# A change to a kernel

A Trainium2 kernel in raw Bass. Each change is traced through the code before it is run; then its result is given, and at the end why.

## The inputs

From the reference program:

~~~python
D_MODEL = 1024
BATCH = 1
SEQ = 256
DEPTH = 1
MEM_LEN = 256
HEAD_DIM = 64
MIX_WIDTH = D_MODEL
DA_WIDTH = MIX_WIDTH // 2
SB_WIDTH = MIX_WIDTH - DA_WIDTH
DA_HEADS = DA_WIDTH // (2 * HEAD_DIM)
DA_V = 2 * HEAD_DIM
SB_HEADS = SB_WIDTH // HEAD_DIM
DA_Q_COLS = DA_HEADS * 2 * HEAD_DIM
DA_K_COLS = DA_HEADS * 2 * HEAD_DIM
DA_V_COLS = DA_HEADS * DA_V
SB_COLS = SB_HEADS * HEAD_DIM
IN_COLS = DA_Q_COLS + DA_K_COLS + DA_V_COLS + 3 * SB_COLS
ROT_DIM = HEAD_DIM // 4
ROPE_THETA = 500000.0
X_HEADS = 4
X_HEAD_DIM = D_MODEL // X_HEADS
D_FF = 4 * D_MODEL
Q_BLOCK = 128
EPS = 1e-6
ROPE_THETA_2 = 10000.0
NORM_EPS = 1e-6
NEG = -1e30
NSA_HEADS = 12
NSA_KV_GROUPS = 3
NSA_HPG = NSA_HEADS // NSA_KV_GROUPS
CMP_BLOCK = 32
CMP_STRIDE = 16
CMP_HIDDEN = 256
SLC_BLOCK = 64
SLC_TOPK = 16
WIN_SIZE = 512
SLC_Q_BLOCK = 64
WIN_Q_BLOCK = 128
DIL_PAIRS = ((128, 1), (512, 4), (2048, 16))
DIL_GROUPS = len(DIL_PAIRS)
DIL_HPG = 4
DIL_HEADS = DIL_GROUPS * DIL_HPG
def setup_inputs(seed=0):
    out = dict(first_inputs(seed))
    for name, value in second_inputs(seed + 1).items():
        if name != "x":
            out[name + "_2"] = value
    return out
def setup_inputs(seed=0):
    import zlib
    import numpy as np
    out = dict(_drawn_inputs(seed))
    spreads = {}
    factors = {'lambda_k1': 3.127,
     'lambda_q2': 3.306,
     'g_subln': 4.834,
     'g_cross': 8.0,
     'g_mem': 8.0,
     'g_mlp': 3.211,
     'norm1_g_2': 7.557,
     'q_norm_a_2': 8.0,
     'k_norm_cmp_2': 8.0,
     'k_norm_slc_2': 8.0,
     'k_norm_win_2': 8.0,
     'cmp_k_pos_2': 5.913,
     'q_norm_b_2': 8.0,
     'k_norm_b_2': 8.0,
     'norm2_g_2': 8.825,
     'cmp_v_pos_2': 6.064}
    for name, (base, spread) in spreads.items():
        noise = np.random.default_rng([zlib.crc32(name.encode()), seed]).standard_normal(out[name].shape)
        drawn = base * np.exp(spread * noise) if base else spread * noise
        out[name] = __import__('jax').numpy.asarray(drawn.astype(out[name].dtype))
    for name, factor in factors.items():
        out[name] = (out[name] * factor).astype(out[name].dtype)
    return out
~~~

## The kernel

This version passes the check below. Parts that the changes do not touch are left out, as marked.

~~~python
import math
from contextlib import ExitStack
import numpy as np
import concourse.bass as bass
from concourse import mybir
D = 1024
S = 256
P = 128
NT = S // P
KT = D // P
HD = 64
EPS = 1e-6
# ... lines 13 to 20 left out
C_ID, C_TRI, C_ONE = 0, 128, 256
# ... lines 22 to 25 left out
C_SMALL = 644
C_CAUS, C_STR, C_DIL = 644, 772, 900
C_ALL = C_DIL + 3 * 384
# ... lines 29 to 56 left out
def build(nc, a, out):
# ... lines 58 to 60 left out
    with ctx:
        def sb(name, shape, dt=f32):
            return ctx.enter_context(nc.sbuf_tensor(name, shape, dt))
        def sem(name):
            return ctx.enter_context(nc.semaphore(name))
        RAW = [sb(f"raw{i}", [P, 2048]) for i in range(3)]
        HI = [sb(f"w_hi{i}", [P, 4096], f32r) for i in range(2)]
        LO = [sb(f"w_lo{i}", [P, 4096], f32r) for i in range(2)]
        XH = [sb(f"x_hi{i}", [P, 2048], f32r) for i in range(2)]
        XL = [sb(f"x_lo{i}", [P, 2048], f32r) for i in range(2)]
        xn = sb("xn", [P, NT, D])
        h = sb("h", [P, NT, D])
        gbuf = [sb(f"gain{i}", [P, D]) for i in range(2)]
        cst = sb("cst", [P, C_SMALL])
        mbf = sb("mbf", [P, P + C_ALL - C_SMALL], bf16)
        AR = sb("arena", [P, 16712])
        ST = sb("small", [P, 1710])
# ... lines 78 to 80 left out
        def small(n):
            st_at[0] += n
            assert st_at[0] <= 1710, st_at[0]
            return ST[:, st_at[0] - n:st_at[0]]
        def bank(b, n=1):
            return PS[:, 512 * b:512 * (b + n)]
        ident = cst[:, C_ID:C_ID + P]
        tri = cst[:, C_TRI:C_TRI + P]
        negones = cst[:, C_ONE:C_ONE + P]
        identb = mbf[:, 0:P]
        def maskb(col, n):
            return mbf[:, P + col - C_SMALL:P + col - C_SMALL + n]
        u_qa, u_ka, u_va, u_vs = (AR[:, 1024 * i:1024 * i + 1024].rearrange("p (t c) -> p t c", t=NT)
                                  for i in range(4))
        qaT, kaT, qsT, ksT = (AR[:, 4096 + 1024 * i:5120 + 1024 * i] for i in range(4))
# ... lines 96 to 101 stand in the diff
        comb1 = AR[:, 15872:16384]
        sq1 = AR[:, 12288:13312]
        qxT = AR[:, 0:2048]
        u2 = AR[:, 0:2 * GM].rearrange("p (t c) -> p t c", t=NT)
        qT = AR[:, 8520:10056]
        kT = AR[:, 10056:11592]
        qbT = AR[:, 11592:13128]
        kbT = AR[:, 13128:14664]
        kdup = [AR[:, 11592:12360], AR[:, 12360:13128]]
        cdup = AR[:, 13128:14664]
        kc2 = AR[:, 11592:13128]
        AT = AR[:, 13128:14568]
# ... lines 114 to 122 left out
        sqb = xn[:, :, :].rearrange("p t c -> p (t c)")[:, 0:1536]
        eps = small(1)
        marks = small(40)
        ss_n, y0_n, nr_n = small(14), small(14), small(14)
        t_nr1, t_nr2 = small(48), small(48)
        rstd_n = small(14)
        r45 = small(2)
        rB, diag = AR[:, 15688:15944], AR[:, 15944:16200]
        den, nmx = small(160), small(160)
        coef = small(4)
        lamv = AR[:, 14848:15104]
        lamp = AR[:, 15104:15232]
# ... lines 135 to 140 stand in the diff
        ang = small(32)
        rn = small(32)
        scs = small(32)
        rp = AR[:, 14336:14848]
        gq = small(6 * 64)
        T1, T2 = gbuf[1][:, 256:384], gbuf[1][:, 384:512]
        ss_h, y0_h, rs_h = small(24), small(24), small(24)
        pe2 = small(32)
        vecs = small(128)
        w2sb = sb("w2sb", [P, 2, 2, 64])
        sgn = small(72)
        smax = small(24)
# ... lines 153 to 162 left out
        scb = gbuf[1][:, 512:872]
        raw_loaded = [sem(f"raw_loaded{i}") for i in range(3)]
        x_loaded, mem_loaded, cst_loaded = sem("x_loaded"), sem("mem_loaded"), sem("cst_loaded")
        msk_loaded, misc_loaded = sem("msk_loaded"), sem("misc_loaded")
        gain_loaded = [sem(f"gain_loaded{i}") for i in range(7)]
        out_stored = sem("out_stored")
# ... lines 169 to 174 stand in the diff
        evac_done = sem("evac_done")
        tb_done = sem("tb_done")
        tb_hi = sem("tb_hi")
        tb_evac = sem("tb_evac")
        xn_ready = sem("xn_ready")
        norm_sq = sem("norm_sq")
        norm_used = sem("norm_used")
        src_ready = sem("src_ready")
        masks_ready = sem("masks_ready")
        rope_arg = sem("rope_arg")
# ... lines 185 to 212 left out
        rb_done, rb_taken = sem("rb_done"), sem("rb_taken")
# ... lines 214 to 217 left out
        strips, halves = [], []
# ... lines 219 to 223 left out
        def row_strip(parts, x, k0, first=False, last=False, mode="acc"):
# ... lines 225 to 250 left out
        MLP1 = len(strips)
# ... lines 252 to 362 left out
        def den_of(n):
            u = units[n]
            if u["kind"] == "dil":
# ... lines 366 to 369 left out
        def z_bank(j):
            return bank(4 + 2 * (j % 2), 2).rearrange("p (h x) -> p h x", h=2)[:, :, 0:384]
        def wide(x):
            return x.rearrange("p (h x) -> p h x", h=2)
        def scores_of(n):
# ... lines 375 to 381 stand in the diff
            v = v if len(v.shape) == 1 else v[0]
            return v.partition_broadcast(P)
        def raw_wait(eng, n):
            eng.wait_ge(raw_loaded[n % 3], 16 * (n // 3 + 1))
# ... lines 386 to 394 stand in the diff
            misc.append((gsub, a["g_subln"][0].partition_broadcast(P)))
            for n, name in enumerate(("q_norm_a_2", "k_norm_slc_2", "k_norm_win_2", "q_norm_b_2",
# ... lines 397 to 402 left out
            misc.insert(0, (posi[:, :], a["positions"][0].rearrange("(t p) -> p t", p=P)))
            gains_at = {18: 2, 26: 3, 36: 4, 38: 5, half_of[IN2 + 13][0]: 6}
# ... lines 405 to 411 stand in the diff
                if n in gains_at:
                    g = gains_at[n]
                    sp.wait_ge(norm_used, g - 1)
                    if g == 6:
                        sp.wait_ge(gates_in, 2)
                    sp.dma_start(gbuf[g % 2][:, :], gain_src(g)).then_inc(gain_loaded[g], 16)
                if n >= 3:
                    if n - 3 < 2:
                        sp.wait_ge(lo_first, n - 2)
                    if n - 3 == 0:
                        sp.wait_ge(lo_done, 1)
                    elif n - 3 == 1:
                        pass
                    elif n - 3 == RAW_W1:
                        sp.wait_ge(raw_used, 1)
# ... lines 427 to 438 stand in the diff
            for b in range(4):
                t, c = b // 2, slice(512 * (b % 2), 512 * (b % 2) + 512)
                sp.wait_ge(res_done, b + 1)
                sp.dma_start(out[0, P * t:P * t + P, c], h[:, t, c]).then_inc(out_stored, 16)
            sp.wait_ge(out_stored, 64)
        @block.gpsimd
        def _(pool):
            for s in range(NS):
# ... lines 447 to 459 left out
                for q, n in enumerate(half_of[s]):
# ... lines 461 to 463 left out
                    for i, (c0, c1) in enumerate(parts):
                        pool.wait_ge(hi_done, 3 * s + 2 * q + i + 1)
                        for d0 in range(c0, c1, 512):
                            d1 = min(d0 + 512, c1)
                            x = nc.gpsimd.tensor_tensor(LO[s % 2][:, 2048 * q + d0:2048 * q + d1], RAW[n % 3][:, d0:d1],
                                                        HI[s % 2][:, 2048 * q + d0:2048 * q + d1].bitcast(f32),
                                                        ALU.subtract)
                        if i == len(parts) - 1:
                            x.then_inc(lo_done, 1)
        @block.scalar
        def _(act):
            chain = [0]
            def link(ins):
                chain[0] += 1
# ... lines 478 to 485 stand in the diff
                                              accum_out=ss_n[:, 2 * i + t:2 * i + t + 1]))
                c = slice(2 * i, 2 * i + 2)
                link(nc.scalar.activation(nr_n[:, c], ss_n[:, c], ACT.Ln, scale=1.0 / D, bias=eps))
                nc.scalar.activation(y0_n[:, c], nr_n[:, c], ACT.Exp, scale=-0.5).then_inc(norm_sq, 1)
            strip_n = [0]
            def hi(s, part=None):
                assert s == strip_n[0]
                strip_n[0] += part != 0
                if s >= 2 and part != 1:
                    act.wait_ge(strip_done, s - 1)
                for q, n in enumerate(half_of[s]):
                    if part is not None and q != part:
                        continue
                    raw_wait(act, n)
                    for c0, c1 in pieces(q, halves[n][1]):
                        nc.scalar.activation(HI[s % 2][:, 2048 * q + c0:2048 * q + c1], RAW[n % 3][:, c0:c1],
                                             ACT.Copy).then_inc(hi_done, 1)
            tb = [0]
            fill = [0]
            def fill_hi():
                buf, done = FILLS[fill[0]]
                act.wait_ge(strip_done, done)
                for b in range(4):
                    t, kh = b // 2, b % 2
                    act.wait_ge(tb_done, tb[0] + 1)
                    dst = XH[buf][:, 1024 * kh:1024 * kh + 1024].rearrange("p (k u) -> p k u", u=S)
                    src = bank(4 + tb[0] % 4).rearrange("p (k u) -> p k u", u=P)
                    nc.scalar.activation(dst[:, :, P * t:P * t + P], src, ACT.Copy).then_inc(tb_hi, 1)
                    tb[0] += 1
                fill[0] += 1
            def exps(n):
# ... lines 517 to 523 left out
                for i in range(last + 1):
                    c = slice(u["w"] * i, u["w"] * i + u["w"])
                    x = nc.scalar.activation(u["pr"][n % 2][:, c], sc[:, i // per, i % per, :], ACT.Exp,
                                             bias=nm[:, i // per, i % per:i % per + 1],
                                             accum_out=dn[:, i // per, i % per:i % per + 1])
                    if i == last:
# ... lines 530 to 544 stand in the diff
            nc.scalar.activation(scs, ang, ACT.Sin).then_inc(rope_sin, 1)
# ... lines 546 to 552 stand in the diff
            hi(7)
            for n in range(U_X):
                exps(n)
                if n >= 4:
                    hi(8, n - 4)
            for half in range(2):
                if half == 0:
                    hi(9, 0)
                js = (2 * half, 2 * half + 1)
# ... lines 562 to 570 left out
                if half == 0:
                    act.wait_ge(sub_sq, 1)
                    link(nc.scalar.activation(y0_s, ss_s, ACT.Ln, scale=1.0 / P, bias=eps))
                    nc.scalar.activation(y0_s, y0_s, ACT.Exp, scale=-0.5).then_inc(sub_y0, 1)
# ... lines 575 to 597 left out
            def mlp(base, a0, abuf, before):
                for i in range(2, 16):
                    hi(base + i)
                    for j in range(8):
                        if up_strip(0, j) == i - 2:
                            act.wait_ge(sq_ready, a0 + j + 1)
                            act.wait_ge(strip_done, down_strip(base, j - 2) + 1 if j >= 2 else before)
                            c = slice(1024 * (j % 2), 1024 * (j % 2) + 1024)
                            nc.scalar.activation(XH[abuf][:, c], act_q, ACT.Copy).then_inc(a_hi, 1)
# ... lines 607 to 615 left out
            def head_stats(i, col, heads):
# ... lines 617 to 623 left out
                nc.scalar.activation(y0_h[:, 0:m], y0_h[:, 0:m], ACT.Exp, scale=-0.5).then_inc(hn_y0, 1)
            hi(IN2 + 3)
            act.wait_ge(evac_done, strips[IN2 + 1]["evac"])
# ... lines 627 to 629 left out
            act.wait_ge(evac_done, strips[IN2 + 3]["evac"])
# ... lines 631 to 634 left out
            nc.scalar.activation(sgn, sgn, ACT.Exp, scale=-1.0).then_inc(sg_exp, 1)
# ... lines 636 to 640 left out
            nc.scalar.activation(y0_h[0:15, 0:3], y0_h[0:15, 0:3], ACT.Exp, scale=-0.5).then_inc(kc_y0, 1)
            act.wait_ge(evac_done, strips[IN2 + 5]["evac"])
            head_stats(3, QB, 12)
            hi(IN2 + 8)
            act.wait_ge(evac_done, strips[IN2 + 6]["evac"])
# ... lines 646 to 679 left out
        def _(dve):
# ... lines 681 to 684 left out
            def link(ins):
                chain[0] += 1
                ins.then_inc(dve_step, 1)
                dve.wait_ge(dve_step, chain[0])
            def signal(sm, n):
                cell = marks[:, marked[0]:marked[0] + 1]
                marked[0] += 1
                assert marked[0] <= marks.shape[1]
                V.tensor_copy(cell, eps).then_inc(sm, n)
            def newton(r, ss, y0, width):
                n = ss.shape[1]
                p = ss.shape[0]
                m, q = t_nr1[0:p, 0:n], t_nr2[0:p, 0:n]
                V.tensor_scalar(m, ss, 1.0 / width, EPS, ALU.mult, ALU.add).then_inc(dve_step, 1)
                chain[0] += 1
                link(V.scalar_tensor_tensor(q, y0, -0.5, y0, ALU.mult, ALU.mult))
                link(V.tensor_tensor(q, q, m, ALU.mult))
                link(V.scalar_tensor_tensor(r, q, 1.5, y0, ALU.add, ALU.mult))
            def bc(ap, shape):
# ... lines 704 to 721 stand in the diff
                for b in range(4):
                    t, kh = b // 2, b % 2
                    dve.wait_ge(tb_hi, 4 * fill[0] + b + 1)
                    c = slice(1024 * kh, 1024 * kh + 1024)
                    dst = XL[buf][:, c].rearrange("p (k u) -> p k u", u=S)[:, :, P * t:P * t + P]
                    sub = XH[buf][:, c].bitcast(f32).rearrange("p (k u) -> p k u", u=S)[:, :, P * t:P * t + P]
                    src = bank(4 + tb[0] % 4).rearrange("p (k u) -> p k u", u=P)
                    V.tensor_tensor(dst, src, sub, ALU.subtract).then_inc(tb_evac, 1)
                    tb[0] += 1
                fill[0] += 1
            def tb_take(fn, last=None):
                dve.wait_ge(tb_done, tb[0] + 1)
# ... lines 734 to 740 stand in the diff
                if d["mode"] == "tok":
                    src = src.rearrange("p (t c) -> p t c", t=NT)[:, :, 0:d["w"]]
                if rows is not None:
                    V.tensor_tensor(dst, src, bc(rows.unsqueeze(2), [P, NT, d["w"]]), ALU.mult).then_inc(evac_done, 1)
                elif rb:
                    V.scalar_tensor_tensor(dst.rearrange("p (c u) -> p c u", u=S),
                                           src.rearrange("p (c u) -> p c u", u=S), scale,
                                           bc(rB.unsqueeze(1), [P, 4, S]), ALU.mult, ALU.mult).then_inc(evac_done, 1)
                elif scale is None:
                    V.tensor_copy(dst, src).then_inc(evac_done, 1)
                else:
                    V.tensor_scalar(dst, src, scale, None, ALU.mult).then_inc(evac_done, 1)
                dve.wait_ge(evac_done, d["evac"])
            def bank_wait(r, b):
                if b < 3:
                    dve.wait_ge(bank_done, 3 * r + b + 1)
                else:
                    dve.wait_ge(strip_done, BANKED[r] + 1)
            def residual(s, gain):
                r = BANKED.index(s)
                for b in range(4):
                    t, c = b // 2, slice(512 * (b % 2), 512 * (b % 2) + 512)
                    bank_wait(r, b)
                    x = V.tensor_tensor(h[:, t, c], h[:, t, c], bank(b), ALU.add)
# ... lines 765 to 768 left out
                    if b == 0 and s in GAIN_OF:
                        dve.wait_ge(gain_loaded[GAIN_OF[s]], 16)
                    V.tensor_tensor(xn[:, t, c], h[:, t, c], gain[:, c], ALU.mult).then_inc(xn_ready, 1)
                if gain is not None:
                    signal(evac_done, 1)
                    signal(src_ready, 1)
# ... lines 775 to 781 stand in the diff
                    x.then_inc(diag_ready, 1)
                bcasts[0] += 1
                dve.wait_ge(rb_done, bcasts[0])
                V.tensor_scalar(rB, dst[:, 0:S], -1.0, None, ALU.mult).then_inc(rb_taken, 1)
# ... lines 786 to 809 stand in the diff
            inv = cst[:, C_INV:C_INV + 8]
            base = rp[:, 0:32].rearrange("p (s t f) -> p s t f", s=2, t=NT)
# ... lines 812 to 822 left out
            V.tensor_scalar(ang, ang, PI_LOW, -PI_LOW, ALU.min, ALU.max).then_inc(rope_arg, 1)
            link(V.tensor_tensor(lamp, lamv[:, 0:128], lamv[:, 128:256], ALU.mult))
            V.tensor_reduce(lams, lamp.rearrange("p (a c) -> p a c", a=2), AX.X, ALU.add).then_inc(lam_arg, 1)
            def rope1(u):
# ... lines 827 to 836 left out
                link(V.tensor_tensor(x1, tmp[0], tmp[1], ALU.subtract))
                V.tensor_tensor(x2, tmp[2], tmp[3], ALU.add).then_inc(qk_ready, 1)
            evac(1, u_ka, rows=rstd_n[:, 0:2])
            dve.wait_ge(rope_sin, 1)
            rope1(u_qa)
            dve.wait_ge(qk_ready, 1)
# ... lines 843 to 854 stand in the diff
                    if i < n1:
                        u = units[i]
                        dve.wait_ge(sc_done, i + 1)
                        V.tensor_reduce(den_of(i)[1], scores_of(i), AX.X, ALU.max, negate=True).then_inc(mx_done, 1)
                    if n0 <= i - 1 < n1:
# ... lines 860 to 862 left out
                        V.tensor_copy(units[i - 1]["pr"][2 + (i - 1) % 2], bank(6)).then_inc(pt_done, 1)
# ... lines 864 to 867 left out
            def post_diff(n, u):
# ... lines 869 to 872 left out
                o = bank(7)[:, 0:P * k].rearrange("p (s c) -> p s c", c=P)
# ... lines 874 to 877 left out
                wv = w.rearrange("p (c h d) -> p h c d", c=2, d=P)
                y = xn[:, u["t"], P * u["hs"][0]:P * u["hs"][0] + P * nh].rearrange("p (h d) -> p h d", d=P)
# ... lines 880 to 889 stand in the diff
            link(V.tensor_scalar(nlam, nlam, -LAM_INIT, None, ALU.add))
            unit_loop(0, U_X, post_diff, hook_diff)
            def sub_norm():
                ya = xn[:, :, 0:512]
# ... lines 894 to 896 left out
                newton(rs_s, ss_s, y0_s, P)
# ... lines 898 to 901 left out
            for half in range(2):
                for j in (2 * half, 2 * half + 1):
                    dve.wait_ge(z_ln, j + 1)
                    V.scalar_tensor_tensor(wide(sbz[j % 2]), z_bank(j), 0.0, wide(sbz[j % 2]),
# ... lines 906 to 912 stand in the diff
            fill_lo()
            residual(11, gbuf[0])
            signal(norm_used, 1)
            fill_lo()
            row_scale(2)
            broadcast_rstd(2, bank(7))
            evac(12, qxT[:, 0:1024], 0.0625, rb=True)
            evac(13, qxT[:, 1024:2048], 0.0625, rb=True)
            def post_cross(n, u):
                k = 2
                link(V.reciprocal(coef[:, 0:k].rearrange("p (r s) -> p r s", r=2), den_of(n)[0]))
                o = bank(7).rearrange("p (s c) -> p s c", c=256)
# ... lines 925 to 935 left out
            def activate(j, done, a0, abuf, i=None):
                def at(count, per_turn):
                    return count if i is None else i * per_turn + count
                dve.wait_ge(strip_done, at(done, 4))
                V.scalar_tensor_tensor(act_q.rearrange("p (c u) -> p c u", u=S),
                                       bank(4 + 2 * (j % 2), 2).rearrange("p (c u) -> p c u", u=S), 0.0,
                                       bc(rB.unsqueeze(1), [P, 4, S]), ALU.max, ALU.mult).then_inc(up_evac, 1)
# ... lines 943 to 948 left out
                V.tensor_tensor(XL[abuf][:, c], act_q, XH[abuf][:, c].bitcast(f32), ALU.subtract).then_inc(a_lo, 1)
                dve.wait_ge(a_lo, at(n, 2))
            def mlp(base, a0, abuf):
                for j in (0, 1):
                    activate(j, up_strip(base, j) + 1, a0, abuf)
                if base == MLP1:
                    dve.wait_ge(gain_loaded[4], 16)
                    dve.wait_ge(gain_loaded[5], 16)
# ... lines 957 to 1021 left out
            for b in range(3):
                dve.wait_ge(tb_done, tb[0] + 1)
                src = bank(4 + tb[0] % 4)
                link(V.tensor_copy(kc2[0:64, 512 * b:512 * b + 512], src[0:64, :]))
                V.tensor_copy(kc2[64:128, 512 * b:512 * b + 512].rearrange("p (g u) -> p g u", u=S)[:, :, 0:S - 1],
                              src[64:128, :].rearrange("p (g u) -> p g u", u=S)[:, :, 1:S]).then_inc(tb_evac, 1)
# ... lines 1028 to 1043 left out
            dve.wait_ge(tb_done, tb[0] + 1)
# ... lines 1045 to 1062 left out
            dve.wait_ge(tb_done, tb[0] + 1)
# ... lines 1064 to 1096 left out
            dve.wait_ge(tb_done, tb[0] + 1)
# ... lines 1098 to 1117 left out
            V.tensor_tensor(s3, s3, bc(smax.unsqueeze(2), [P, 24, CMP_N]), ALU.subtract).then_inc(cs_arg, 1)
# ... lines 1119 to 1132 left out
            for b in range(3):
# ... lines 1134 to 1136 left out
                else:
                    dve.wait_ge(tb_done, tb[0] + 1)
                    src = bank(4 + tb[0] % 4)
                    link(V.tensor_copy(xn[:, t, c:768], src[:, 0:768 - c]))
                    V.tensor_copy(xn[:, t + 1, 0:c + 512 - 768], src[:, 768 - c:512]).then_inc(tb_evac, 1)
# ... lines 1142 to 1163 left out
            def post_dil(n, u):
                k = len(u["segs"])
                c = 512 + 64 * u["hs"][0]
                V.tensor_copy(u2[:, u["t"], c:c + 64 * k].rearrange("p (s r c) -> p r s c", r=2, c=64),
                              bank(7)[:, 0:64 * k].rearrange("p (r s c) -> p r s c", r=2, c=64)).then_inc(post_done, 1)
            gate_cols = [QB, QB + 512, QB + 1024, QA]
            def gate_evac(g):
                s = IN2 + 9 + g
                dve.wait_ge(strip_done, s + 1)
# ... lines 1173 to 1175 left out
                dve.wait_ge(evac_done, strips[s]["evac"])
# ... lines 1177 to 1183 left out
            def dilation_max():
# ... lines 1185 to 1187 left out
                V.tensor_tensor(lse, lse, bc(d8v[0].unsqueeze(2), [P, NT, 3, 4]), ALU.subtract).then_inc(dl_arg, 1)
# ... lines 1189 to 1213 left out
            for b in range(4):
# ... lines 1215 to 1220 left out
                V.tensor_tensor(xn[:, t, c], xn[:, t, c], gb, ALU.add).then_inc(xn_ready, 1)
# ... lines 1222 to 1230 left out
        def _(pe):
            T = nc.tensor
# ... lines 1233 to 1248 left out
            def steps_of(s):
                m = strips[s]["mode"]
                outer = NT if m == "tok" else 4
                inner = 4 if m in ("acc", "down", "mixed") else KT
                return [(o, k) for o in range(outer) for k in range(inner)]
            def strip(s, first=0, last=None, fill_waits={}, i=None):
                def at(count, per_turn):
                    return count if i is None else i * per_turn + count
                steps = steps_of(s)
# ... lines 1258 to 1260 left out
                hi_, lo_ = HI[s % 2], LO[s % 2]
                xh, xl = XH[d["x"]], XL[d["x"]]
                if first == 0:
                    pe.wait_ge(lo_done, at(los(half_of[s][0]), 8))
# ... lines 1265 to 1272 left out
                        pe.wait_ge(a_lo, at(a_n[0], 2))
                b0 = 4 + 2 * (d["j"] % 2) if m == "up" else d.get("pair", 0)
# ... lines 1275 to 1286 stand in the diff
                        x = three(bank(b0 + o)[:, 0:w], xh[:, x0:x0 + P], xl[:, x0:x0 + P],
                                  hi_[:, c:c + w], lo_[:, c:c + w], k == 0, k == KT - 1, False)
                    elif m in ("T", "up"):
                        c = 2048 * (k // 4) + w * (k % 4) + P * o
                        dst = PS[:, 512 * b0 + S * o:512 * b0 + S * o + S]
                        x = three(dst, xh[:, S * k:S * k + S], xl[:, S * k:S * k + S],
                                  hi_[:, c:c + P], lo_[:, c:c + P], k == 0, k == KT - 1, True)
                    else:
                        t, n = o // 2, o % 2
                        c = 1024 * k + 512 * n
                        x0 = S * (d["k0"] + k) + P * t
# ... lines 1298 to 1306 left out
                if last == len(steps):
                    x.then_inc(strip_done, 1)
# ... lines 1309 to 1314 left out
            def fill(k, posts={}):
                for b in range(4):
                    if b in posts:
                        pe.wait_ge(post_done, posts[b])
                    t, kh = b // 2, b % 2
                    pe.wait_ge(xn_ready, 4 * fills[0] + b + 1)
                    dst = tb_bank()
                    for q in range(4):
                        c = P * (4 * kh + q)
                        last = T.transpose(dst[:, P * q:P * q + P], xn[:, t, c:c + P], ident)
                    last.then_inc(tb_done, 1)
                fills[0] += 1
            def broadcast_rstd(dst):
                bcasts[0] += 1
                pe.wait_ge(diag_ready, 2 * bcasts[0])
                T.matmul(dst[:, 0:S], negones, diag, start=True, stop=True).then_inc(rb_done, 1)
            def head_T(src, n_pairs):
                for b in range(n_pairs // 2):
                    dst = tb_bank()
                    for q in range(4):
                        pair, t = 2 * b + q // 2, q % 2
                        last = T.transpose(dst[:, P * q:P * q + P], src(pair, t), ident)
                    last.then_inc(tb_done, 1)
            def unit_loop(n0, n1, hook):
                for i in range(n0, n1 + 2):
                    if i < n1:
# ... lines 1341 to 1350 left out
                        for k in range(per):
                            for r in range(2):
                                qk = u["segs"][per * r + k]["qk"]
                                for x, (q, kk) in enumerate(qk):
                                    first = mask is None and k == 0 and x == 0
                                    last = T.matmul(sc[:, r, k, :], q, kk, start=first, stop=x == len(qk) - 1,
                                                    skip_group_check=True)
# ... lines 1358 to 1381 left out
            def row_strips(s):
                strip(s, fill_waits={0: tb[0] - 3, 8: tb[0] - 1})
                pe.wait_ge(tb_evac, tb[0])
                strip(s + 1)
            def mlp_products(s0, s1):
                strip(s0)
                broadcast_rstd(bank(0))
                strip(s0 + 1)
                pe.wait_ge(rb_taken, bcasts[0])
                strip(s0 + 2)
                with pe.Fori(0, MLP_TURNS) as i:
                    for s in range(s0 + 3, s0 + 7):
                        strip(s, i=i)
# ... lines 1395 to 1409 stand in the diff
            strip(4)
# ... lines 1411 to 1423 stand in the diff
                if j >= 2:
                    pe.wait_ge(z_at, j - 1)
                b = z_bank(j)
                for hh in range(2):
                    T.matmul(b[:, hh, :].rearrange("p (s c) -> p s c", c=P)[:, 0:3:2, :], identb,
                             maskb(C_STR, P).unsqueeze(1).broadcast_to([P, 2, P]), start=True, stop=False,
                             skip_group_check=True)
                for kt in range(2):
                    for hh in range(2):
                        r = slice(64 * hh, 64 * hh + 64)
                        last = T.matmul(b[:, hh, 256 * kt:256 * kt + S - P * kt],
# ... lines 1435 to 1437 left out
            def z_sums(j):
                pe.wait_ge(z_sp, j + 1)
                b, sp = z_bank(j), sbz[j % 2]
                for hh in range(2):
                    T.matmul(b[:, hh, :], tri, sp[:, 384 * hh:384 * hh + 384], start=False, stop=True,
                             skip_group_check=True)
# ... lines 1444 to 1459 left out
            for half in range(2):
# ... lines 1461 to 1466 left out
                pe.wait_ge(evac_done, strips[7]["evac"])
# ... lines 1468 to 1476 left out
            pe.wait_ge(evac_done, strips[13]["evac"])
# ... lines 1478 to 1485 left out
            strip(IN2, fill_waits={0: tb[0] - 2, 8: tb[0]})
# ... lines 1487 to 1490 left out
            T.transpose(dst[:, 0:32], vecs[0:32, :], ident[0:32, 0:32]).then_inc(tb_done, 1)
# ... lines 1492 to 1500 left out
            raw_wait(pe, RAW_W1)
# ... lines 1502 to 1510 left out
            last.then_inc(tb_done, 1)
# ... lines 1512 to 1516 left out
            last.then_inc(tb_done, 1)
# ... lines 1518 to 1527 left out
            last.then_inc(tb_done, 1)
# ... lines 1529 to 1536 left out
            last.then_inc(tb_done, 1)
# ... lines 1538 to 1545 left out
            last.then_inc(tb_done, 1)
            strip(IN2 + 8)
            pe.wait_ge(pc_ready, 1)
            for lo4, hi4 in ((0, 4), (4, 6)):
# ... lines 1550 to 1552 left out
                last.then_inc(tb_done, 1)
# ... lines 1554 to 1556 left out
            for b, dst in enumerate(dsts):
# ... lines 1558 to 1560 left out
                last.then_inc(tb_done, 1)
# ... lines 1562 to 1567 left out
            def hook2(i):
                k = i - U_A
                if k == 0:
                    pe.wait_ge(evac_done, strips[IN2 + 10]["evac"])
# ... lines 1572 to 1581 left out
            fill(9)
            pe.wait_ge(tb_evac, tb[0])
            mlp_products(MLP2, NS)
def _pieces():
# ... lines 1586 to 1589 left out
        p = math.floor(rest / q) * q
        out.append(p)
        rest -= p
# ... lines 1593 to 1599 stand in the diff
        "cmp_k_pos_2", "cmp_k_w1_2", "cmp_k_w2_2", "cmp_v_pos_2", "cmp_v_w1_2", "cmp_v_w2_2",
        "q_norm_b_2", "k_norm_b_2", "w_o_a_2", "w_o_b_2", "w_out_2", "norm2_g_2", "w_up_2", "w_down_2"]
def kernel(**inputs):
    import numpy as _np
    import concourse.bacc as _bacc
    from concourse import mybir as _mybir
    from concourse.bass_utils import run_bass_kernel_spmd as _run
    nc = _bacc.Bacc("TRN2", target_bir_lowering=False, num_devices=1, dynamic_dma_scratch_size=1024)
    arrays, aps = {}, {}
    for name in _INS:
# ... lines 1610 to 1615 stand in the diff
    build(nc, aps, out)
    r = _run(nc, [arrays], core_ids=[0])
    return r.results[0]["out"]
~~~

## The check

Each version is built for the chip and then run in the instruction-level simulator with its race detector on. The run must end, and the outputs must be finite and agree with the reference within bounds. A version can fail by a data race, a semaphore race, a deadlock, NaN or inf, wrong values, a read of memory that it has not written, or a refusal by the build. The simulator fills memory that was never written with NaN and refuses most reads of bytes that still belong to an earlier tile.

## Change 1, to the kernel above

~~~diff
--- before.py
+++ after.py
@@ -96,6 +96,9 @@
         kmT = AR[:, 8192:10240]
         vm = AR[:, 10240:12288].rearrange("p (t c) -> p t c", t=NT)
         memx = vm
+        xT, memT = AR[:, 5120:7168], AR[:, 12288:14336]
+        msk = AR[:, 8192:8192 + C_ALL - C_SMALL]
+        rBm = AR[:, 1536:1792]
         pr1 = [AR[:, 12288 + 512 * i:12800 + 512 * i] for i in range(4)]
         sbz = [AR[:, 0:768], AR[:, 14336:15104]]
         sba = [AR[:, 768:1536], AR[:, 15104:15872]]
@@ -135,6 +138,7 @@
         lams = small(2)
         lame = small(2)
         nlam = small(1)
+        gT = small(2 * KT)
         gsub = small(128)
         ss_s, y0_s, rs_s = small(8), small(8), small(8)
         posf = small(2)
@@ -169,6 +173,9 @@
         hi_done = sem("hi_done")
         lo_done = sem("lo_done")
         lo_first = sem("lo_first")
+        raw_first, gT_loaded, memT_loaded = sem("raw_first"), sem("gT_loaded"), sem("memT_loaded")
+        xT_loaded = [sem("xT_loaded0"), sem("xT_loaded1")]
+        split_hi, split_lo = sem("split_hi"), sem("split_lo")
         w1_loaded = sem("w1_loaded")
         raw_used = sem("raw_used")
         strip_done = sem("strip_done")
@@ -375,7 +382,7 @@
             half = bank(4 - 2 * (n % 2), 2).rearrange("p (r x) -> p r x", r=2)[:, :, 0:256]
             return half.rearrange("p r (s w) -> p r s w", w=units[n]["w"])
         NORMS = ["g_mix", "g_mem", "g_cross", "g_mlp", "g_final", "norm1_g_2", "norm2_g_2"]
-        FILLS = [(0, 0), (1, 0), (0, 6), (1, 10), (0, 12), (1, 14), (1, MLP1 + 14),
+        FILLS = [(0, 6), (1, 10), (0, 12), (1, 14), (1, MLP1 + 14),
                  (0, MLP1 + 16), (1, IN2 + 13), (0, IN2 + 15)]
         def gain_src(g):
             v = a[NORMS[g]]
@@ -386,9 +393,8 @@
         block = ctx.enter_context(nc.Block())
         @block.sync
         def _(sp):
-            sp.dma_start(h[:, :, :], a["x"].rearrange("o (t p) d -> p (o t) d", p=P)).then_inc(x_loaded, 16)
-            sp.dma_start(gbuf[0][:, :], gain_src(0)).then_inc(gain_loaded[0], 16)
-            sp.dma_start(cst[:, :], a["cst"][:, 0:C_SMALL]).then_inc(cst_loaded, 16)
+            sp.dma_start(gT, a["gT"]).then_inc(gT_loaded, 16)
+            sp.dma_start(xT[:, 0:1024], a["xT"][:, 0:1024]).then_inc(xT_loaded[0], 16)
             misc = []
             for n, name in enumerate(("lambda_q1", "lambda_q2", "lambda_k1", "lambda_k2")):
                 misc.append((lamv[:, 64 * n:64 * n + 64], a[name][0].partition_broadcast(P)))
@@ -405,7 +411,7 @@
             for n, (src, size, s) in enumerate(halves):
                 if n in W1_AT:
                     sp.wait_ge(norm_used, 4)
-                    sp.wait_ge(tb_done, 32)
+                    sp.wait_ge(tb_done, 24)
                     for dst, kv, k0, nk in W1_PARTS[2 * W1_AT.index(n):2 * W1_AT.index(n) + 2]:
                         src1 = a[kv][0].rearrange("(k p) n -> p k n", p=P)[:, k0:k0 + nk, :]
                         sp.dma_start(dst, src1).then_inc(w1_loaded, 16)
@@ -427,12 +433,20 @@
                     else:
                         sp.wait_ge(lo_done, los(n - 3))
                 dst = RAW[n % 3][:, 0:size].rearrange("p (k n) -> p k n", k=src.shape[1])
+                if n == 0:
+                    sp.dma_start(dst[:, 0:2, :], src[:, 0:2, :]).then_inc(raw_first, 16)
+                    sp.dma_start(xT[:, 1024:2048], a["xT"][:, 1024:2048]).then_inc(xT_loaded[1], 16)
+                    dst, src = dst[:, 2:4, :], src[:, 2:4, :]
                 sp.dma_start(dst, src).then_inc(raw_loaded[n % 3], 16)
+                if n == 2:
+                    sp.dma_start(h[:, :, :], a["x"].rearrange("o (t p) d -> p (o t) d", p=P)).then_inc(x_loaded, 16)
                 if n == 3:
+                    sp.dma_start(cst[:, :], a["cst"][:, 0:C_SMALL]).then_inc(cst_loaded, 16)
+                    sp.dma_start(memT, a["memT"]).then_inc(memT_loaded, 16)
+                if n == 4:
                     sp.dma_start(memx, a["mem"].rearrange("o (t p) d -> p (o t) d", p=P)).then_inc(mem_loaded, 16)
-                    sp.dma_start(gbuf[1][:, :], gain_src(1)).then_inc(gain_loaded[1], 16)
-                if n == 4:
-                    sp.dma_start(AR[:, 0:C_ALL - C_SMALL], a["cst"][:, C_SMALL:C_ALL]).then_inc(msk_loaded, 16)
+                if n == 5:
+                    sp.dma_start(msk, a["cst"][:, C_SMALL:C_ALL]).then_inc(msk_loaded, 16)
                 with nc.allow_non_contiguous_dma(reason="one position per partition"):
                     for small_dst, small_src in misc[6 * (n - 5):6 * (n - 4)] if 5 <= n <= 7 else []:
                         sp.dma_start(small_dst, small_src).then_inc(misc_loaded, 16)
@@ -478,8 +492,6 @@
                 ins.then_inc(act_step, 1)
                 act.wait_ge(act_step, chain[0])
             def norm_stats(i, src):
-                if i == 1:
-                    act.wait_ge(norm_used, i)
                 junk = AR[:, 4096:5120] if i == 0 else sq_junk
                 for t in range(NT):
                     link(nc.scalar.activation(xn[:, t, :] if i == 1 else junk, src[:, t, :], ACT.Square,
@@ -530,15 +542,31 @@
                         x.then_inc(ex_done, 1)
             act.wait_ge(rope_arg, 1)
             nc.scalar.activation(lame[:, 0:1], eps, ACT.Copy)
-            fill_hi()
-            hi(0)
+            def split(buf, src, k0):
+                for k in range(k0, k0 + 4):
+                    c = slice(S * k, S * k + S)
+                    nc.scalar.activation(XH[buf][:, c], src[:, c], ACT.Copy,
+                                         scale=gT[:, KT * buf + k:KT * buf + k + 1]).then_inc(split_hi, 1)
+            act.wait_ge(gT_loaded, 16)
+            act.wait_ge(xT_loaded[0], 16)
+            split(0, xT, 0)
+            act.wait_ge(raw_first, 16)
+            nc.scalar.activation(HI[0][:, 0:1024], RAW[0][:, 0:1024], ACT.Copy).then_inc(hi_done, 1)
+            act.wait_ge(xT_loaded[1], 16)
+            split(0, xT, 4)
+            raw_wait(act, 0)
+            nc.scalar.activation(HI[0][:, 1024:2048], RAW[0][:, 1024:2048], ACT.Copy).then_inc(hi_done, 1)
+            raw_wait(act, 1)
+            nc.scalar.activation(HI[0][:, 2048:4096], RAW[1][:, 0:2048], ACT.Copy).then_inc(hi_done, 1)
+            strip_n[0] = 1
             hi(1)
             act.wait_ge(x_loaded, 16)
-            act.wait_ge(rope_arg, 1)
             norm_stats(0, h)
             hi(2)
+            act.wait_ge(memT_loaded, 16)
+            split(1, memT, 0)
+            split(1, memT, 4)
             act.wait_ge(mem_loaded, 16)
-            act.wait_ge(tb_done, 4)
             norm_stats(1, memx)
             hi(3)
             act.wait_ge(rope_arg, 2)
@@ -546,7 +574,6 @@
             act.wait_ge(lam_arg, 1)
             nc.scalar.activation(lame, lams, ACT.Exp).then_inc(lam_exp, 1)
             hi(4)
-            fill_hi()
             tb[0] += 4
             hi(5)
             hi(6)
@@ -704,18 +731,12 @@
                 return ap.broadcast_to(shape)
             tb = [0]
             fill = [0]
-            def norm_apply(i, src, dst, into_xn):
-                dve.wait_ge(norm_sq, i + 1)
-                dve.wait_ge(gain_loaded[i], 16)
-                newton(rstd_n[:, 2 * i:2 * i + 2], ss_n[:, 2 * i:2 * i + 2], y0_n[:, 2 * i:2 * i + 2], D)
-                for t in range(NT):
-                    x = V.scalar_tensor_tensor(dst[:, t, :], src[:, t, :], rstd_n[:, 2 * i + t:2 * i + t + 1],
-                                               gbuf[i % 2][:, :], ALU.mult, ALU.mult)
-                    if into_xn:
-                        x.then_inc(xn_ready, 2)
-                    else:
-                        link(x)
-                signal(norm_used, 1)
+            def split_x(buf, src):
+                for k in range(KT):
+                    c = slice(S * k, S * k + S)
+                    dve.wait_ge(split_hi, KT * buf + k + 1)
+                    V.scalar_tensor_tensor(XL[buf][:, c], src[:, c], gT[:, KT * buf + k:KT * buf + k + 1],
+                                           XH[buf][:, c].bitcast(f32), ALU.mult, ALU.subtract).then_inc(split_lo, 1)
             def fill_lo():
                 buf, done = FILLS[fill[0]]
                 dve.wait_ge(strip_done, done)
@@ -734,7 +755,7 @@
                 fn(bank(4 + tb[0] % 4)).then_inc(tb_evac, 1)
                 tb[0] += 1
                 dve.wait_ge(tb_evac, tb[0])
-            def evac(s, dst, scale=None, rows=None, rb=False):
+            def evac(s, dst, scale=None, rows=None, rb=False, rB=rB):
                 d = strips[s]
                 dve.wait_ge(strip_done, s + 1)
                 src = bank(d["pair"], 2)
@@ -775,7 +796,7 @@
             def row_scale(i):
                 dve.wait_ge(norm_sq, i + 1)
                 newton(rstd_n[:, 2 * i:2 * i + 2], ss_n[:, 2 * i:2 * i + 2], y0_n[:, 2 * i:2 * i + 2], D)
-            def broadcast_rstd(i, dst):
+            def broadcast_rstd(i, dst, rB=rB):
                 for t in range(NT):
                     x = V.tensor_scalar(diag[:, P * t:P * t + P], ident, rstd_n[:, 2 * i + t:2 * i + t + 1], None,
                                         ALU.mult)
@@ -786,24 +807,17 @@
                 dve.wait_ge(rb_taken, bcasts[0])
             V.memset(eps, EPS).then_inc(rope_arg, 1)
             dve.wait_ge(rope_arg, 1)
-            dve.wait_ge(x_loaded, 16)
-            dve.wait_ge(gain_loaded[0], 16)
-            for b in range(4):
-                t, c = b // 2, slice(512 * (b % 2), 512 * (b % 2) + 512)
-                V.tensor_tensor(xn[:, t, c], h[:, t, c], gbuf[0][:, c], ALU.mult).then_inc(xn_ready, 1)
-            signal(norm_used, 1)
-            fill_lo()
+            dve.wait_ge(gT_loaded, 16)
+            for loaded in xT_loaded:
+                dve.wait_ge(loaded, 16)
+            split_x(0, xT)
+            signal(norm_used, 2)
             for n_hi, raw, c0, c1 in ((2, 0, 1024, 2048), (3, 1, 2048, 4096)):
                 dve.wait_ge(hi_done, n_hi)
                 V.tensor_tensor(LO[0][:, c0:c1], RAW[raw][:, c0 - 2048 * raw:c1 - 2048 * raw],
                                 HI[0][:, c0:c1].bitcast(f32), ALU.subtract).then_inc(lo_first, 1)
-            dve.wait_ge(msk_loaded, 16)
-            V.tensor_copy(mbf[:, P:], AR[:, 0:C_ALL - C_SMALL]).then_inc(masks_ready, 1)
-            V.tensor_copy(identb, ident).then_inc(masks_ready, 1)
-            dve.wait_ge(masks_ready, 2)
             row_scale(0)
             evac(0, u_qa, rows=rstd_n[:, 0:2])
-            norm_apply(1, memx, xn, True)
             dve.wait_ge(cst_loaded, 16)
             dve.wait_ge(misc_loaded, 16 * 16)
             link(V.tensor_copy(posf, posi[:, :]))
@@ -843,12 +857,18 @@
             rope1(u_ka)
             evac(2, u_va, rows=rstd_n[:, 0:2])
             broadcast_rstd(0, bank(4))
+            dve.wait_ge(memT_loaded, 16)
+            split_x(1, memT)
             evac(3, qsT, 0.125, rb=True)
-            fill_lo()
             for x, dst, scale in ((0, qaT, 0.125), (1, kaT, 1.0)):
                 for b in range(2):
                     tb_take(lambda src: V.tensor_scalar(dst[:, 512 * b:512 * b + 512], src, scale, None, ALU.mult))
+            dve.wait_ge(msk_loaded, 16)
+            V.tensor_copy(mbf[:, P:], msk).then_inc(masks_ready, 1)
+            V.tensor_copy(identb, ident).then_inc(masks_ready, 1)
             evac(4, ksT, 1.0, rb=True)
+            row_scale(1)
+            broadcast_rstd(1, bank(7), rBm)
             evac(5, u_vs, rows=rstd_n[:, 0:2])
             def unit_loop(n0, n1, post, hook):
                 for i in range(n0, n1 + 2):
@@ -880,10 +900,9 @@
                 link(V.tensor_tensor(y, wv[:, :, 0, :], wv[:, :, 1, :], ALU.add))
             def hook_diff(i):
                 if i == 3:
-                    evac(6, kmT[:, 0:1024])
+                    evac(6, kmT[:, 0:1024], 1.0, rb=True, rB=rBm)
                 if i == 7:
-                    evac(7, kmT[:, 1024:2048])
-            dve.wait_ge(tb_done, 8)
+                    evac(7, kmT[:, 1024:2048], 1.0, rb=True, rB=rBm)
             link(V.tensor_scalar(gsub, gsub, 1.0 - LAM_INIT, None, ALU.mult))
             dve.wait_ge(lam_exp, 1)
             link(V.tensor_tensor(nlam, lame[:, 1:2], lame[:, 0:1], ALU.subtract))
@@ -906,7 +925,7 @@
                                            ALU.max, ALU.add).then_inc(z_sp, 1)
                 if half == 0:
                     sub_norm()
-                evac(8 + half, vm[:, :, 512 * half:512 * half + 512])
+                evac(8 + half, vm[:, :, 512 * half:512 * half + 512], rows=rstd_n[:, 2:4])
             dve.wait_ge(z_pv, 4)
             for t in range(NT):
                 V.tensor_copy(xn[:, t, 512:1024], bank(2 + t)).then_inc(xn_ready, 2)
@@ -1275,12 +1294,8 @@
                 for n_step, (o, k) in enumerate(steps[first:last]):
                     if n_step in fill_waits:
                         pe.wait_ge(tb_evac, fill_waits[n_step])
-                    if s == 0 and first + n_step == 0:
-                        pe.wait_ge(lo_first, 1)
                     if first + n_step == (2 if m in ("acc", "down", "mixed") else 4):
                         pe.wait_ge(lo_done, at(los(half_of[s][1]), 8))
-                        if s == 0:
-                            pe.wait_ge(lo_first, 2)
                     if m == "tok":
                         c = 2048 * (k // 4) + w * (k % 4)
                         x0 = S * k + P * o
@@ -1395,15 +1410,36 @@
                 ups[0] += 2 * (MLP_TURNS - 1)
                 a_n[0] += 2 * (MLP_TURNS - 1)
                 strip(s1 - 1)
-            pe.wait_ge(cst_loaded, 16)
-            fill(0)
-            strip(0, fill_waits={0: tb[0] - 2, 8: tb[0]})
+            def first_strip():
+                d, hi_, lo_, xh, xl = strips[0], HI[0], LO[0], XH[0], XL[0]
+                steps = [(o, k, 512 * k, S * k + P * o) for o, k in steps_of(0)]
+                for o, k, c, x0 in steps:
+                    if o == 0:
+                        pe.wait_ge(split_hi, k + 1)
+                        if k in (0, 2, 4):
+                            pe.wait_ge(hi_done, 1 + k // 2)
+                    T.matmul(bank(d["pair"] + o), xh[:, x0:x0 + P], hi_[:, c:c + 512], start=k == 0, stop=False,
+                             skip_group_check=True)
+                for o, k, c, x0 in steps:
+                    if o == 0:
+                        pe.wait_ge(split_lo, k + 1)
+                    T.matmul(bank(d["pair"] + o), xl[:, x0:x0 + P], hi_[:, c:c + 512], start=False, stop=False,
+                             skip_group_check=True)
+                for o, k, c, x0 in steps:
+                    if o == 0 and k == 0:
+                        pe.wait_ge(lo_done, 1)
+                    if o == 0 and k in (2, 4):
+                        pe.wait_ge(lo_first, k // 2)
+                    last = T.matmul(bank(d["pair"] + o), xh[:, x0:x0 + P], lo_[:, c:c + 512], start=False, stop=k == 7,
+                                    skip_group_check=True)
+                last.then_inc(strip_done, 1)
+            first_strip()
             strip(1)
             strip(2)
             strip(3)
+            pe.wait_ge(cst_loaded, 16)
             broadcast_rstd(bank(4))
             pe.wait_ge(rb_taken, 1)
-            fill(1)
             pe.wait_ge(qk_ready, 2)
             for u in (u_qa, u_ka):
                 head_T(lambda pair, t: u[:, t, P * pair:P * pair + P], 4)
@@ -1411,13 +1447,16 @@
             strip(5)
             pe.wait_ge(masks_ready, 2)
             pe.wait_ge(tb_evac, tb[0])
+            broadcast_rstd(bank(7))
             pe.wait_ge(evac_done, strips[2]["evac"])
+            pe.wait_ge(split_lo, 2 * KT)
             def hook1(i):
                 if i < 3:
                     strip(6, 11 * i, min(32, 11 * i + 11))
                 elif i > 3:
                     strip(7, 8 * (i - 4), 8 * (i - 3))
                 if i == 0:
+                    pe.wait_ge(rb_taken, 2)
                     pe.wait_ge(evac_done, strips[5]["evac"])
             unit_loop(0, U_X, hook1)
             def z_scores(j):
@@ -1593,7 +1632,7 @@
     return out + [float(np.float32(rest))]
 TWO_PI = _pieces()
 PI_LOW = float(np.nextafter(np.float32(math.pi), np.float32(0)))
-TB_Y2 = 58
+TB_Y2 = 50
 _INS = ["x", "mem", "positions", "g_mix", "w_in", "lambda_q1", "lambda_k1", "lambda_q2", "lambda_k2",
         "g_subln", "w_out", "g_cross", "g_mem", "w_xq", "w_xkv", "w_xo", "g_mlp", "w_up", "w_down",
         "g_final", "norm1_g_2", "w_in_2", "q_norm_a_2", "k_norm_cmp_2", "k_norm_slc_2", "k_norm_win_2",
@@ -1610,6 +1649,13 @@
         v = _np.ascontiguousarray(inputs[name])
         arrays[f"in_{name}"] = v
         aps[name] = nc.dram_tensor(f"in_{name}", v.shape, _mybir.dt.from_np(v.dtype), kind="ExternalInput").ap()
+    for name in ("x", "mem"):
+        v = _np.asarray(inputs[name])[0].T.reshape(KT, P, S).transpose(1, 0, 2).reshape(P, KT * S)
+        arrays[f"in_{name}T"] = _np.ascontiguousarray(v)
+        aps[f"{name}T"] = nc.dram_tensor(f"in_{name}T", v.shape, _mybir.dt.float32, kind="ExternalInput").ap()
+    v = _np.concatenate([_np.asarray(inputs[name]).reshape(KT, P).T for name in ("g_mix", "g_mem")], axis=1)
+    arrays["in_gT"] = _np.ascontiguousarray(v)
+    aps["gT"] = nc.dram_tensor("in_gT", v.shape, _mybir.dt.float32, kind="ExternalInput").ap()
     arrays["in_cst"] = constants()
     aps["cst"] = nc.dram_tensor("in_cst", arrays["in_cst"].shape, _mybir.dt.float32, kind="ExternalInput").ap()
     out = nc.dram_tensor("out", (1, S, D), _mybir.dt.float32, kind="ExternalOutput").ap()
~~~

### Trace

1. The hunks in order.
- Arena views: xT = AR 5120:7168, memT = AR 12288:14336, msk = AR 8192:9600 (C_ALL 2052 minus C_SMALL 644 is 1408), rBm = AR 1536:1792.
- `gT = small(2 * KT)`: 16 more columns of ST.
- New semaphores raw_first, gT_loaded, memT_loaded, xT_loaded[0..1], split_hi, split_lo.
- FILLS loses its first two entries.
- SP: gT and xT columns 0:1024 go first; half 0 is cut in two; h after n==2, cst and memT after n==3, memx after n==4, msk after n==5; the W1 wait becomes tb_done 24.
- ACT: split replaces fill_hi; hi(0) is written out by hand.
- DVE: split_x replaces norm_apply; evac and broadcast_rstd gain an rB parameter; masks move; mem's rstd goes to rBm, evac 6 to 9.
- PE: first_strip replaces fill(0) and strip(0); fill(1) goes; a second broadcast uses bank 7.
- TB_Y2 58 to 50; host arrays xT, memT, gT.

2. Host layout. `T.reshape(KT, P, S).transpose(1, 0, 2)` puts feature 128k+p, token u at row p, column 256k+u. first_strip reads `x0 = S * k + P * o`, the same layout. gT column k (g_mix) or 8+k (g_mem) matches `KT * buf + k`. Closed.

3. Who writes XH[0] and XL[0] before PE reads them? ACT waits gT_loaded and xT_loaded[0], then writes k=0..3 with one split_hi each; k=4..7 follow xT_loaded[1], which covers columns 1024:2048. The scale is a [P,1] fp32 operand, which the Trainium skill allows for ACTIVATE. DVE waits split_hi k+1 and writes gT*xT - XH. PE's second pass waits split_lo k+1. Strips 1 to 5 come after all eight, in PE order. Closed.

4. HI[0], LO[0], RAW[0]. raw_first covers columns 0:1024 (k=0,1), hi_done 1; raw_loaded[0]=16 covers 1024:2048, hi_done 2; raw 1 gives hi_done 3. PE waits `hi_done, 1 + k // 2` at k=0,2,4: values 1,2,3, which match. Pool subtracts the first piece after hi_done 1 (lo_done 1); DVE gives lo_first 1 for k=2,3 and lo_first 2 for k=4..7. The third pass waits exactly these. SP refills RAW[0] at n=3 only after lo_first 1 and lo_done 1, and RAW[1] after lo_first 2. strip_n is set to 1, so hi(1)'s assert holds.

5. PSUM in first_strip: banks pair+0 and pair+1 each get start at k==0 of pass one and stop at k==7 of pass three. No second start falls in the same bank, so the bits are kept. strip_done rises once. Closed.

6. Is there a cycle at the front? SP n=3 needs lo_first 1: DVE does split_x(0), needing only xT_loaded[1], queued before the rest of half 0. h is queued after n=2, ahead of n=3, so norm_stats(0) can finish. hi(2) needs strip_done 1, which needs only strip 0's inputs. misc ends at n=7, whose lo wait needs hi(2), not hi(3). evac(0) needs norm_sq 1. hi(3) follows memT (n=3) and memx (n=4). No cycle.

7. DVE no longer waits x_loaded, though residual(11) reads h. ACT waits x_loaded before norm_stats(0), then norm_sq reaches 1, which `row_scale(0)` waits for. The order is transitive. Closed.

8. xT overlaps kaT (5120:6144) and qsT (6144:7168). ACT's reads finished before DVE's split_x(0), which waits split_hi 8; DVE itself read xT long before evac(3) and the tb_take writes, with link waits and other completed DVE work between. The junk at 4096:5120 is disjoint and precedes norm_sq 1, thus precedes qaT. Closed.

9. memT overlaps pr1. ACT and DVE both finish reading it before mx_done for unit 0, and exps(0) follows the max. rp starts at 14336, just past memT's end. memx (10240:12288) is read only by norm_stats(1); evac(8) follows row_scale(1), which waits norm_sq 2. Closed.

10. msk overlaps kmT. `V.tensor_copy(mbf[:, P:], msk)` follows msk_loaded; kmT is written at hook_diff(3) on the same engine after many waited instructions. identb reads ident after DVE's cst_loaded wait. PE waits masks_ready 2. Closed.

11. Is rBm clear of u_ka's data? Columns 1536:1792 lie in u_ka, read by PE's head_T. DVE's four tb_take calls each wait tb_done, so these reads end before broadcast_rstd(1). sbz[0] and sba[0] stop at 1536. qxT covers it only in evac 13's time frame, after evac(7). comb1 at 15872 would strike rB, not rBm. Closed.

12. Second broadcast. DVE: evac(4) needs strip 4; row_scale(1) needs norm_sq 2; diag is rewritten after rb_done 1. PE: strip(5), masks_ready 2 (set before evac(4)), tb_evac 4, diag_ready 4, then bank 7. All four tb banks have been emptied. hook1 at i==0 waits rb_taken 2 before later work in bank 7. evac's and broadcast's `rB=rB` default keeps the old buffer elsewhere. The cross-attention broadcast on PE is partly left out; bcasts is incremented on both sides, and the printed wait on evac_done of strip 13 lies after rb_taken on DVE.

13. Counters. Two fills removed: 8 fewer tb_done, 8 fewer tb_evac, so 32 to 24 and 58 to 50 agree; 8 is 0 modulo 4, so banks do not move. xn_ready loses 4+4 and fills loses 2: `4 * fills[0] + b + 1` still fits. FILLS starts at (0, 6) and (1, 10), strips 0-5 and 6-9 being done. ACT's remaining `tb[0] += 4` matches head_T's four banks. The removed `tb_done, 8` guarded xn transposes that no longer exist.

14. norm_used: `signal(norm_used, 2)` replaces two single increments; gains 2 and 3 wait 1 and 2, and gbuf has no earlier reader now. The next signal still makes 3, and the W1 wait of 4 keeps its meaning. The removed ACT wait on norm_used guarded xn as junk; xn now has no earlier user, and post_diff writes it after norm_sq 2.

15. Values: strips 6 and 7 are scaled per token by rBm across [4, S]; 8 and 9 by rows rstd_n 2:4. Each equals normalising before the product, since the gain is already in memT's split. PE waits split_lo 16 before strip 6, which implies split_hi 16.

16. ST: does 16 more columns break `assert st_at[0] <= 1710`? Printed calls: 83 through nr_n, 515 through nmx, 524 through nlam, 540 with gT, 694 through posf, 790 through scs, 1174 with gq, 1246, 1278, 1406, 1478, 1502 with smax. 208 columns remain for the calls in lines that are left out, 153 to 162 among them. This stays undecided; no printed line shows an overflow.

17. Weighing. No fault follows from the printed lines. The riskiest new access is rBm inside u_ka, closed by the tb_take waits on tb_done; next is memT under pr1, closed by split_x preceding mx_done. The leftover doubt is the unseen ST total, which would be a refusal. The forecast is a pass.

Verdict before the run: it passes the check (chance of passing: 80 in 100).

### Result

The version passed the check. It also gave the right result on a Trainium2 chip.

## Why change 1 passed

A near version failed with a semaphore race:

~~~text
SemaphoreRace: Activation (I-1091) waits for semaphore $121 xT_loaded >= 16, which can be met by SP (I-53) (incremented it to 16) and also by SP (I-55) (incremented it to 32): on hardware the wait may pass after either.
~~~

From that version to this one:

~~~diff
--- before.py
+++ after.py
@@ -174,6 +174,6 @@
         lo_done = sem("lo_done")
         lo_first = sem("lo_first")
-        raw_first, gT_loaded, xT_loaded, memT_loaded = (sem("raw_first"), sem("gT_loaded"), sem("xT_loaded"),
-                                                        sem("memT_loaded"))
+        raw_first, gT_loaded, memT_loaded = sem("raw_first"), sem("gT_loaded"), sem("memT_loaded")
+        xT_loaded = [sem("xT_loaded0"), sem("xT_loaded1")]
         split_hi, split_lo = sem("split_hi"), sem("split_lo")
         w1_loaded = sem("w1_loaded")
@@ -395,5 +395,5 @@
         def _(sp):
             sp.dma_start(gT, a["gT"]).then_inc(gT_loaded, 16)
-            sp.dma_start(xT[:, 0:1024], a["xT"][:, 0:1024]).then_inc(xT_loaded, 16)
+            sp.dma_start(xT[:, 0:1024], a["xT"][:, 0:1024]).then_inc(xT_loaded[0], 16)
             misc = []
             for n, name in enumerate(("lambda_q1", "lambda_q2", "lambda_k1", "lambda_k2")):
@@ -436,5 +436,5 @@
                 if n == 0:
                     sp.dma_start(dst[:, 0:2, :], src[:, 0:2, :]).then_inc(raw_first, 16)
-                    sp.dma_start(xT[:, 1024:2048], a["xT"][:, 1024:2048]).then_inc(xT_loaded, 16)
+                    sp.dma_start(xT[:, 1024:2048], a["xT"][:, 1024:2048]).then_inc(xT_loaded[1], 16)
                     dst, src = dst[:, 2:4, :], src[:, 2:4, :]
                 sp.dma_start(dst, src).then_inc(raw_loaded[n % 3], 16)
@@ -549,9 +549,9 @@
                                          scale=gT[:, KT * buf + k:KT * buf + k + 1]).then_inc(split_hi, 1)
             act.wait_ge(gT_loaded, 16)
-            act.wait_ge(xT_loaded, 16)
+            act.wait_ge(xT_loaded[0], 16)
             split(0, xT, 0)
             act.wait_ge(raw_first, 16)
             nc.scalar.activation(HI[0][:, 0:1024], RAW[0][:, 0:1024], ACT.Copy).then_inc(hi_done, 1)
-            act.wait_ge(xT_loaded, 32)
+            act.wait_ge(xT_loaded[1], 16)
             split(0, xT, 4)
             raw_wait(act, 0)
@@ -809,5 +809,6 @@
             dve.wait_ge(rope_arg, 1)
             dve.wait_ge(gT_loaded, 16)
-            dve.wait_ge(xT_loaded, 32)
+            for loaded in xT_loaded:
+                dve.wait_ge(loaded, 16)
             split_x(0, xT)
             signal(norm_used, 2)
~~~

It could most easily have broken where ACT starts on the first half of xT while the second half is also in flight. SP issues both from one queue: columns 0:1024 with `then_inc(xT_loaded[0], 16)`, columns 1024:2048 with `then_inc(xT_loaded[1], 16)`. `act.wait_ge(xT_loaded[0], 16)` can be met only by the first transfer, so `split(0, xT, 0)` reads landed columns; `split(0, xT, 4)` follows `xT_loaded[1]`, and DVE waits for both.

In the near version both transfers raised one `xT_loaded`, and ACT waited for 16 and later 32. The message names the wait for 16: met by SP I-53, which took it to 16, and also by SP I-55, which took it to 32. Nothing makes SP wait for the first transfer before issuing the second. The rule comes from the message and agrees with the Trainium skill's DMA page: a transfer counts through up to 16 independent engines, so early increments of the second can fill the count while part of the first is missing. The near version on a chip: not run.

The first weight half is also cut in two, and likewise has its own `raw_first` apart from `raw_loaded[0]`.

The trace in hindsight. The forecast was right. Two steps are worded too strongly. Step 6 says that `split_x(0)` needs only `xT_loaded[1]`, yet it also waits for `gT_loaded`, `xT_loaded[0]` and ACT's `split_hi`, and ACT waits for `raw_first` before its second half; all of these are queued ahead of n=3, so no cycle follows. Step 8 has ACT's reads of xT finish before `split_x(0)`, but each slice waits only for `split_hi` k+1, so only the last slice follows all of them; the later writes to kaT and qsT still come after. Step 3 came nearest to the deciding point: it paired the wait on xT_loaded[0] with columns k=0..3 and xT_loaded[1] with 1024:2048, but never asked what one shared semaphore would allow. Step 4 did the same for raw_first. Step 17 ranked rBm and memT as riskiest rather than the split loads. Recounted: ST reaches 1502 of 1710 on the printed calls, and tb_done falls by 8, matching 32 to 24 and 58 to 50. The run settles step 16's doubt over the ST total and step 12's over the later broadcast. Steps 4 (Pool's pieces), 9 (exps following mx_done), 12 and 16 rested in part on left-out lines.

To carry over. When a change cuts one load into several DMAs so that compute can start on the first part, check that no wait for that part uses a semaphore that a later DMA also raises, unless that DMA's increments are ordered after the wait or after the increments that the wait counts.
